# A change to a kernel

A Trainium2 kernel in raw Bass. Each change is traced through the code before it is run; then its result is given, and at the end why.

## The inputs

From the reference program:

~~~python
D_MODEL = 2048
BATCH = 1
SEQ = 256
DEPTH = 1
RMS_EPS = 1e-6
ROPE_THETA = 10000.0
MIX_WIDTH = D_MODEL
HG_WIDTH = MIX_WIDTH // 2
HG_DK = 128
HG_DV = 128
HG_HEADS = HG_WIDTH // HG_DV
HG_CHUNK = 64
NSA_WIDTH = MIX_WIDTH - HG_WIDTH
NSA_DH = 64
NSA_HEADS = NSA_WIDTH // NSA_DH
NSA_KV = 2
NSA_REP = NSA_HEADS // NSA_KV
CMP_LEN = 32
CMP_STRIDE = 16
CMP_HIDDEN = 256
SEL_LEN = 64
SEL_TOP = 16
WINDOW = 512
Q_BLOCK = 128
MEM_LEN = 256
X_HEADS = 4
X_DH = 128
D_FF = ((8 * D_MODEL // 3) + 255) // 256 * 256
IN_SIZES = (HG_HEADS * HG_DK, HG_HEADS * HG_DK, HG_WIDTH, HG_WIDTH,
            NSA_WIDTH,
            NSA_KV * NSA_DH, NSA_KV * NSA_DH,
            NSA_KV * NSA_DH, NSA_KV * NSA_DH,
            NSA_KV * NSA_DH, NSA_KV * NSA_DH,
            NSA_HEADS * 3)
D_IN = sum(IN_SIZES)
kernel_name = "hybrid_hgrn2_nsa_macaron_layer"
~~~

The reference program's inputs, by name, type and shape:

~~~text
x: float32 [1, 256, 2048]
mem: float32 [1, 256, 2048]
positions: int32 [1, 256]
ffn1_norm: float32 [1, 2048]
ffn1_w_gate: float32 [1, 2048, 5632]
ffn1_w_up: float32 [1, 2048, 5632]
ffn1_w_down: float32 [1, 5632, 2048]
mix_norm: float32 [1, 2048]
w_in: float32 [1, 2048, 5936]
hgrn_lb_logits: float32 [2, 1024]
hgrn_out_norm: float32 [1, 1024]
nsa_cmp_pe: float32 [1, 32, 64]
nsa_cmp_k_w1: float32 [1, 2048, 256]
nsa_cmp_k_w2: float32 [1, 256, 64]
nsa_cmp_v_w1: float32 [1, 2048, 256]
nsa_cmp_v_w2: float32 [1, 256, 64]
w_out: float32 [1, 2048, 2048]
xattn_norm: float32 [1, 2048]
mem_norm: float32 [1, 2048]
xattn_wq: float32 [1, 2048, 512]
xattn_wk: float32 [1, 2048, 512]
xattn_wv: float32 [1, 2048, 512]
xattn_wo: float32 [1, 512, 2048]
ffn2_norm: float32 [1, 2048]
ffn2_w_gate: float32 [1, 2048, 5632]
ffn2_w_up: float32 [1, 2048, 5632]
ffn2_w_down: float32 [1, 5632, 2048]
final_norm: float32 [2048]
~~~

## The kernel

This version passes the check below. Parts that the changes do not touch are left out, as marked.

~~~python
from contextlib import ExitStack
import concourse.bass as bass
from concourse import mybir
P = 128
F32 = mybir.dt.float32
F32R = mybir.dt.float32r
I32 = mybir.dt.int32
U8 = mybir.dt.uint8
ALU = mybir.AluOpType
ACT = mybir.ActivationFunctionType
AX_X = mybir.AxisListType.X
D = 2048
SEQ = 256
NT = SEQ // P
MEM = 256
EPS = 1e-6
D_FF = 5632
HG_HEADS, HG_D = 8, 128
HG_W = HG_HEADS * HG_D
NSA_HEADS, NSA_KV, DH = 16, 2, 64
REP = NSA_HEADS // NSA_KV
CMP_LEN, CMP_STRIDE, CMP_HIDDEN = 32, 16, 256
N_CMP = (SEQ - CMP_LEN) // CMP_STRIDE + 1
CPAD = 16
X_HEADS, X_DH = 4, 128
D_IN = 4 * HG_W + NSA_HEADS * DH + 6 * NSA_KV * DH + NSA_HEADS * 3
C_NSA = 4 * HG_W
C_KV = NSA_HEADS * DH
# ... lines 29 to 37 left out
NW = 512
KT_U = 2
SLOTS = 4
KD = D // P
KF = D_FF // P
U_G = KD // KT_U
U_D = KF // KT_U
FF_CHUNKS = D_FF // NW
D_CHUNKS = D // NW
# ... lines 47 to 52 stand in the diff
CMP = -1
MID = ([(g, j) for g in range(5) for j in range(U_G)] + [(5, j) for j in range(6)]
       + [(CMP, j) for j in range(U_G)] + [(5, j) for j in range(6, U_G)]
# ... lines 56 to 72 left out
U_MEMK = U_OUT + U_G * D_CHUNKS
U_XQ = U_MEMK + U_G
U_MEMV = U_XQ + U_G
# ... lines 76 to 82 stand in the diff
GATE2 = -2
XO_GATE = ((0, 0), (0, 1), (1, 0), (1, 1), (2, 0), (2, 1), (GATE2, 0), (GATE2, 1), (3, 0), (3, 1))
assert len(XO_GATE) == U_XOG * D_CHUNKS + 2
U_DN2 = U_GU2 + 2 * U_G * FF_CHUNKS
U_END = U_DN2 + U_D * D_CHUNKS
B_H1 = 0
# ... lines 89 to 93 left out
B_H2 = B_F2N + 4
# ... lines 95 to 98 left out
LEVELS = [1, 2, 4, 8, 16, 32, 64]
CB = 32
N_IN = 5
def layer_program(nc, a, c, out):
    with ExitStack() as ctx:
        def sem(name):
            return ctx.enter_context(nc.semaphore(name))
        arena = ctx.enter_context(nc.sbuf_tensor("arena", [P, 206 * 1024], U8))
        base = (nc.sbuf_base - 206 * 1024 + 63) // 64 * 64
        at = [base]
        def put(name, shape, dt, size=4):
            n = size
            for s in shape[1:]:
                n *= s
# ... lines 113 to 119 stand in the diff
        xt_end = at[0]
        w_raw_at = at[0]
        w_raw = put("w_raw", [P, SLOTS, KT_U, NW], F32)
        w_hi = put("w_hi", [P, SLOTS, KT_U, NW], F32R)
        w_lo = put("w_lo", [P, SLOTS, KT_U, NW], F32R)
# ... lines 125 to 131 stand in the diff
        mem_x = [nc.alloc_sbuf_tensor_at(f"mem_x{i}", [P, NT, NW], F32, offset=keep + 4096 * i) for i in range(2)]
        memt_raw = [nc.alloc_sbuf_tensor_at(f"memt_raw{i}", [P, 4, MEM], F32, offset=keep + 4096 * i) for i in range(2)]
# ... lines 134 to 146 left out
        var = put("var", [P, 6, NT], F32)
        std = put("std", [P, 6, NT], F32)
# ... lines 149 to 154 stand in the diff
        ffT_lo = put("ffT_lo", [P, KF, SEQ], F32R)
        ff_end = at[0]
# ... lines 157 to 183 left out
        gate = place("gate", [P, NT, NSA_HEADS, 3], o2 + 7680)
# ... lines 185 to 225 left out
        psum = ctx.enter_context(nc.psum_tensor("psum", [P, 8, 512], F32))
        pair = [psum[:, 0:2, :], psum[:, 2:4, :]]
        turn = [psum[:, 4:6, :].rearrange("p b (k t) -> p (b k) t", t=SEQ),
                psum[:, 6:8, :].rearrange("p b (k t) -> p (b k) t", t=SEQ)]
        gate2 = psum[:, 6:8, :]
        hturn = [psum[:, 4 + 2 * b:6 + 2 * b, :].rearrange("p b (k t) -> p (b k) t", t=SEQ) for b in range(2)]
# ... lines 232 to 237 stand in the diff
        turn_lo = sem("turn_lo")
        const_loaded = sem("const_loaded")
# ... lines 240 to 244 left out
        mem_sq = sem("mem_sq")
# ... lines 246 to 249 left out
        xs_lo = sem("xs_lo")
        x_loaded = [sem(f"x_loaded{i}") for i in range(4)]
        sq_done = sem("sq_done")
# ... lines 253 to 260 left out
        gate_ready = sem("gate_ready")
        h_ready = sem("h_ready")
        x_ready = sem("x_ready")
# ... lines 264 to 339 left out
        xo_lo = sem("xo_lo")
# ... lines 341 to 347 left out
        fn_loaded = sem("fn_loaded")
        fn_applied = sem("fn_applied")
        out_scaled = sem("out_scaled")
        out_ready = sem("out_ready")
        stored = sem("stored")
# ... lines 353 to 360 stand in the diff
                if not first:
                    sp.wait_ge(w_lo_ready, u - (SLOTS - 1))
                sp.dma_start(w_raw[:, slot, :, 0:src.shape[2]], src).then_inc(w_loaded[slot], 16)
            def load_mem(i):
                sp.dma_start(mem_x[i % 2][:], a["mem"][:, i * NW:(i + 1) * NW].rearrange("(t p) n -> p t n", p=P))\
                  .then_inc(mem_loaded[i % 2], 16)
            def load_memt(i):
                sp.dma_start(memt_raw[i % 2][:], a["memt"][4 * P * i:4 * P * (i + 1), :].rearrange("(k p) t -> p k t", p=P))\
                  .then_inc(memt_loaded[i % 2], 16)
            def load_xt(j):
# ... lines 371 to 413 stand in the diff
                    sp.dma_start(lvl_f32[:], c["lvl_mask"]).then_inc(mask_loaded, 16)
                src = cols(a["cw1"], j, 0, NW) if g == CMP else cols(a["w_in"], j, *IN_GROUPS[g])
                load(U_IN + i, (U_IN + i) % SLOTS, src)
            for i, (n, j) in enumerate(OUT_ORDER):
                u = U_OUT + i
                if i == OUT_NSA + SLOTS:
                    sp.wait_ge(unit_done, U_OUT + OUT_NSA)
# ... lines 421 to 423 left out
            for u0, w in ((U_MEMK, a["wk"]), (U_XQ, a["wq"]), (U_MEMV, a["wv"])):
                for j in range(U_G):
                    if u0 == U_MEMK and j in (0, 2):
                        sp.wait_ge(memt_lo, j // 2 + 1)
                        load_memt(j // 2 + 2)
# ... lines 429 to 440 stand in the diff
                sp.dma_start(out[rows, 0:C_ACT], x[:, t, 0:C_ACT]).then_inc(stored, 16)
                if t == 0:
                    sp.wait_ge(out_scaled, 1)
                    sp.dma_start(out[rows, C_ACT:D - NW], x[:, t, C_ACT:D - NW]).then_inc(stored, 16)
                sp.wait_ge(out_ready, 2 * t + 2)
                sp.dma_start(out[rows, D - NW:], hb[:, t, :]).then_inc(stored, 16)
            sp.wait_ge(stored, 16 * 6)
        @block.scalar
        def _(act):
            chain = [0]
            def link(ins):
                chain[0] += 1
                ins.then_inc(act_step, 1)
                act.wait_ge(act_step, chain[0])
            def split(u, slot, turn_no, first=False):
                act.wait_ge(w_loaded[slot], 16 * turn_no)
                if not first:
                    act.wait_ge(unit_done, u - (SLOTS - 1))
                nc.scalar.activation(w_hi[:, slot], w_raw[:, slot], ACT.Copy).then_inc(w_hi_ready, 1)
# ... lines 460 to 467 left out
            def take(b, pos, dst, kt, scale=None, junk=None):
                act.wait_ge(turned, b + 1)
                if scale is None:
                    nc.scalar.activation(dst[:, kt:kt + 4, :] if isinstance(kt, int) else dst[:, bass.ts(kt[0], 4), :],
                                         turn[pos], ACT.Copy).then_inc(turn_hi, 1)
                    return
                for j in range(4):
                    last = nc.scalar.activation(dst[:, kt + j, :], turn[pos][:, j, :], ACT.Copy,
                                                scale=vec[:, scale + j:scale + j + 1])
                last.then_inc(turn_hi, 1)
# ... lines 478 to 510 left out
            def mem_squares(n):
                act.wait_ge(mem_loaded[n % 2], 16 * (n // 2 + 1))
                for t in range(NT):
                    last = nc.scalar.activation(sg[:, t, :], mem_x[n % 2][:, t, :], ACT.Square,
                                                accum_out=ss[:, N_MEM, t, n:n + 1])
                last.then_inc(mem_sq, 1)
                act.wait_ge(mem_sq, n + 1)
# ... lines 518 to 520 left out
            for j in range(FIRST):
                for k in range(KT_U):
# ... lines 523 to 526 left out
                    kt, last = KT_U * j + k, k == KT_U - 1
                    nc.scalar.activation(xT_hi[:, kt, :], xt_raw[:, kt, :], ACT.Copy,
                                         scale=vec[:, V_F1 + kt:V_F1 + kt + 1]).then_inc(xs_hi if last else first_hi, 1)
                    if j == 0:
                        act.wait_ge(w_loaded[0] if k else w_first, 16)
                    elif k == 0:
                        act.wait_ge(w_loaded[j], 16)
                    nc.scalar.activation(w_hi[:, j, k, :], w_raw[:, j, k, :], ACT.Copy)\
                      .then_inc(w_hi_ready if last else first_hi, 1)
# ... lines 536 to 559 stand in the diff
                                act.wait_ge(x_loaded[X_SQ.index(k)], 16)
                                squares(x, N_F1, X_SQ.index(k))
# ... lines 562 to 584 stand in the diff
                        step(u0 + U_D * n + k)
                        if k == 4:
                            if n == 0:
                                take(b_h + FF_CHUNKS - 1, 0, ffT_hi, KF - 4)
                            elif b_x is not None:
                                take(b_x + n - 1, 0, xT_hi, 4 * (n - 1), s_x + 4 * (n - 1))
# ... lines 591 to 598 stand in the diff
                                act.wait_ge(lb_exp, 1)
                                nc.scalar.activation(lb_w[:, 2:4, :], lb_w[:, 0:2, :], ACT.Exp).then_inc(lb_exp, 1)
# ... lines 601 to 604 left out
                    if b_x is None and n == D_CHUNKS - 1:
                        nc.scalar.activation(std[:, norm, :], rstd[:, N_F2, :], ACT.Sqrt)
                        for t in range(NT):
                            act.wait_ge(fin_ready, t + 1)
                            nc.scalar.activation(sg[:, t, :], x[:, t, n * NW:(n + 1) * NW], ACT.Square,
                                                 accum_out=ss[:, norm, t, n:n + 1]).then_inc(fin_sq, 1)
                            act.wait_ge(fin_var, t + 1)
                            nc.scalar.activation(std[:, norm, t:t + 1], var[:, norm, t:t + 1], ACT.Sqrt).then_inc(fin_std, 1)
                            act.wait_ge(fin_rstd, t + 1)
                            nc.scalar.activation(x[:, t, C_ACT:D - NW], x[:, t, C_ACT:D - NW], ACT.Copy,
                                                 scale=rstd[:, norm, t:t + 1]).then_inc(out_scaled, 1)
                        return
                    act.wait_ge(x_ready, xr + n + 1)
# ... lines 618 to 844 left out
        def _(dve):
            chain = [0]
            def link(ins):
                chain[0] += 1
                ins.then_inc(dve_step, 1)
                dve.wait_ge(dve_step, chain[0])
            def split(u, slot):
                dve.wait_ge(w_hi_ready, u + 1)
                nc.vector.tensor_tensor(w_lo[:, slot], w_raw[:, slot], w_hi[:, slot].bitcast(F32), ALU.subtract)\
                  .then_inc(w_lo_ready, 1)
# ... lines 855 to 873 left out
            def take(b, pos, lo, klo, hi, khi, scale=None):
                dve.wait_ge(turn_hi, b + 1)
                if scale is None:
                    dyn = not isinstance(klo, int)
                    lo_v = lo[:, bass.ts(klo[0], 4), :] if dyn else lo[:, klo:klo + 4, :]
                    hi_v = hi[:, bass.ts(khi[0], 4), :] if dyn else hi[:, khi:khi + 4, :]
                    nc.vector.tensor_tensor(lo_v, turn[pos], hi_v.bitcast(F32), ALU.subtract).then_inc(turn_lo, 1)
                    return
                for j in range(4):
                    last = nc.vector.scalar_tensor_tensor(
                        out=lo[:, klo + j, :], in0=turn[pos][:, j, :], scalar=vec[:, scale + j:scale + j + 1],
                        in1=hi[:, khi + j, :].bitcast(F32), op0=ALU.mult, op1=ALU.subtract)
                last.then_inc(turn_lo, 1)
# ... lines 887 to 919 left out
            def trig_angles():
# ... lines 921 to 933 left out
                nc.vector.tensor_scalar(a2, a2, TWO_PI / 4, None, ALU.add).then_inc(trig_args, 1)
            nc.vector.memset(warm_up[:], 0.0).then_inc(warm_set, 1)
            nc.vector.memset(std[:, N_F1, :], 0.0).then_inc(warm, 1)
            for j in range(FIRST):
                for k in range(KT_U):
                    kt, last = KT_U * j + k, k == KT_U - 1
# ... lines 940 to 943 left out
                    lo = nc.vector.scalar_tensor_tensor(
                        out=xT_lo[:, kt, :], in0=xt_raw[:, kt, :], scalar=vec[:, V_F1 + kt:V_F1 + kt + 1],
                        in1=xT_hi[:, kt, :].bitcast(F32), op0=ALU.mult, op1=ALU.subtract)
                    if last:
                        lo.then_inc(xs_lo, 1)
# ... lines 949 to 951 left out
                    nc.vector.tensor_tensor(w_lo[:, j, k, :], w_raw[:, j, k, :], w_hi[:, j, k, :].bitcast(F32), ALU.subtract)\
                      .then_inc(w_lo_ready if last else first_lo, 1)
# ... lines 954 to 985 stand in the diff
                    last = nc.vector.scalar_tensor_tensor(out=xc, in0=src[:, t, :], scalar=factor, in1=xc,
                                                          op0=ALU.mult, op1=ALU.add)
                last.then_inc(x_ready, 1)
            def ffn_down(u0, b_h, b_x, s_x):
                for n in range(D_CHUNKS):
# ... lines 991 to 1004 left out
                                lower_bound()
                                trig_angles()
# ... lines 1007 to 1018 stand in the diff
            fill(4)
            take(B_MIXN + 3, 0, xT_lo, 12, xT_hi, 12, V_MIX + 12)
# ... lines 1021 to 1025 left out
            for t in range(NT):
                qv = z_n[:, t, 0:C_KV].rearrange("p (h x d) -> p h x d", x=2, d=DH // 2)
                kv = z_n[:, t, C_KV:C_GATE].rearrange("p (a b g x d) -> p a b g x d", a=3, b=2, g=2, x=2)
                for part in range(4):
                    v, n = (qv, NSA_HEADS) if part == 0 else (kv[:, part - 1, 0], NSA_KV)
                    t1, t2 = v[:, :, 0, :], v[:, :, 1, :]
# ... lines 1032 to 1370 left out
        def _(pe):
            def unit(u, slot, hi, khi, lo, klo, dst, width, first, last, by_tile=False):
                if by_tile:
                    pe.wait_ge(first_lo, u + 1)
                else:
                    pe.wait_ge(w_lo_ready, u + 1)
                for kk in range(KT_U):
                    if by_tile and kk:
                        pe.wait_ge(xs_lo, u + 1)
                        pe.wait_ge(w_lo_ready, u + 1)
                    for t in range(NT):
                        ts = slice(t * P, (t + 1) * P)
                        passes = ((hi[:, khi + kk, ts], w_hi), (hi[:, khi + kk, ts], w_lo), (lo[:, klo + kk, ts], w_hi))
                        for n, (act_t, w) in enumerate(passes):
                            mm = nc.tensor.matmul(dst[:, t, 0:width], act_t, w[:, slot, kk, 0:width],
                                                  start=(first and kk == 0 and n == 0),
                                                  stop=(last and kk == KT_U - 1 and n == 2))
                mm.then_inc(unit_done, 1)
            def half_unit(u, k0, dst, t, last):
                if t == 0:
                    pe.wait_ge(w_lo_ready, u + 1)
                ts = slice(t * P, (t + 1) * P)
                for kk in range(KT_U):
                    passes = ((ffT_hi[:, k0 + kk, ts], w_hi), (ffT_hi[:, k0 + kk, ts], w_lo), (ffT_lo[:, k0 + kk, ts], w_hi))
                    for n, (act_t, w) in enumerate(passes):
                        mm = nc.tensor.matmul(dst[:, t, :], act_t, w[:, u % SLOTS, kk, :], start=False,
                                              stop=(last and kk == KT_U - 1 and n == 2))
                if last:
                    mm.then_inc(fin_done, 1)
            def batch(b, pos, src, wait_taken=True):
                if wait_taken:
                    pe.wait_ge(turn_lo, b)
                for j in range(4):
                    for t in range(NT):
                        tr = nc.tensor.transpose(turn[pos][:, j, t * P:(t + 1) * P], src(j, t), ident[:])
                tr.then_inc(turned, 1)
            def x_tiles(n):
                return lambda j, t: x[:, t, (4 * n + j) * P:(4 * n + j + 1) * P]
# ... lines 1409 to 1445 stand in the diff
                        if n == 0 and k == 0:
                            pe.wait_ge(gate_ready, base_c + FF_CHUNKS)
                        if n == 1 and k == 0:
                            pe.wait_ge(h_ready, base_c + FF_CHUNKS)
                        if n >= 2 and k == 0:
                            pe.wait_ge(x_ready, xr + n - 1)
                        if n == 0 and k == U_D - 2:
                            pe.wait_ge(turn_lo, b_h + FF_CHUNKS)
# ... lines 1454 to 1456 left out
                            continue
                        unit(u, u % SLOTS, ffT_hi, 2 * k, ffT_lo, 2 * k, pair[n % 2], NW, k == 0, k == U_D - 1)
# ... lines 1459 to 1465 stand in the diff
            ffn_up(U_GU1, None, B_H1, None, None, 0)
            ffn_down(U_DN1, B_H1, B_MIXN, 0, 0)
            mid = [0]
            def fill(n):
                for _ in range(n):
# ... lines 1471 to 1473 left out
                    if g == CMP:
                        if j == 0:
                            pe.wait_ge(z_ready, 5)
                        pe.wait_ge(w_lo_ready, u + 1)
                        for kk in range(KT_U):
                            for n_, (tok, w) in enumerate(((blk_hi, w_hi), (blk_hi, w_lo), (blk_lo, w_hi))):
                                mm = nc.tensor.matmul(psum[0:66, 0, :], tok[:, 2 * j + kk, :], w[:, u % SLOTS, kk, :],
                                                      start=(j == 0 and kk == 0 and n_ == 0),
                                                      stop=(j == U_G - 1 and kk == KT_U - 1 and n_ == 2))
                        mm.then_inc(unit_done, 1)
# ... lines 1484 to 1840 left out
def constants():
# ... lines 1842 to 1855 left out
    half = DH // 2
# ... lines 1857 to 1866 left out
def kernel(**inputs):
# ... lines 1868 to 1871 left out
    laid = {
        "x": inputs["x"][0], "mem": inputs["mem"][0], "pos": inputs["positions"][0],
        "xt": inputs["x"][0].T, "memt": inputs["mem"][0].T,
# ... lines 1875 to 1888 stand in the diff
        arrays["in_" + name] = np.ascontiguousarray(value)
        given[name] = nc.dram_tensor("in_" + name, arrays["in_" + name].shape,
                                     mybir.dt.from_np(arrays["in_" + name].dtype), kind="ExternalInput").ap()
    for name, value in constants().items():
        arrays["c_" + name] = value
        tables[name] = nc.dram_tensor("c_" + name, value.shape, mybir.dt.from_np(value.dtype),
                                      kind="ExternalInput").ap()
# ... lines 1896 to 1899 left out
~~~

## The check

Each version is built for the chip and then run in the instruction-level simulator with its race detector on. The run must end, and the outputs must be finite and agree with the reference within bounds. A version can fail by a data race, a semaphore race, a deadlock, NaN or inf, wrong values, a read of memory that it has not written, or a refusal by the build. The simulator fills memory that was never written with NaN and refuses most reads of bytes that still belong to an earlier tile. The race detector takes semaphore waits and drains, with what follows from them, as order. Queue order serves between TensorE's matmuls and transposes, except in the row-tile case below; on another engine it does not order a compute instruction's write after an earlier compute instruction's read, whatever the distance. It also counts as data races, when nothing orders them, two engines on one PSUM bank and 32-partition quadrant, reads included; two matmuls from different row tiles of one tiling mode into one bank and quadrant; and two Pool instructions in which different Q7 cores both read or both write the same 16 partitions, the cores being counted from each operand's start partition. A wait on an engine's compute instruction covers its earlier compute instructions. Most reads of SBUF or PSUM bytes last written under another tensor's name are refused, padding included.

## Change 1, to the kernel above

~~~diff
--- before.py
+++ after.py
@@ -47,6 +47,17 @@
 IN_GROUPS = ([(C_NSA + C_KV, NW), (C_NSA + C_KV + NW, D_IN - C_NSA - C_KV - NW),
               (C_NSA, NW), (C_NSA + NW, NW)]
              + [(c, NW) for c in (1024, 1536, 0, 512, 2048, 2560, 3072, 3584)])
+PAIRS = ((0, 1), (2, 3))
+PAIR_AT = (0, 8)
+W_KT = [0] * KD
+for _i, _p in enumerate(PAIR_AT):
+    W_KT[_p], W_KT[_p + 1] = PAIRS[_i]
+_rest = [p for p in range(KD) if p not in PAIR_AT and p - 1 not in PAIR_AT]
+for _kt, _p in enumerate(_rest):
+    W_KT[_p] = 2 * len(PAIRS) + _kt
+U_CH = KD
+MID_EV = PAIR_AT[-1] + 1
+TURN_H = 12
 U_GU1 = 0
 U_DN1 = U_GU1 + 2 * U_G * FF_CHUNKS
 U_IN = U_DN1 + U_D * D_CHUNKS
@@ -76,7 +87,9 @@
 U_XO = U_MEMV + U_G
 U_XOG = X_HEADS // KT_U
 MEMT_AT = (7, 9, 15)
+MEM_SQ = ((0, 14), (0, 15), (1, 10), (1, 11))
 X_AT, X_SQ = (6, 8, 9, 10), (5, 7, 9, 11)
+X_BACK = (13, 15, 17, 19)
 WARM = 16
 FIRST = 2
 U_GU2 = U_XO + U_XOG * D_CHUNKS
@@ -113,7 +126,12 @@
             t = nc.alloc_sbuf_tensor_at(name, shape, dt, offset=at[0])
             at[0] += (n + 31) // 32 * 32
             return t
+        x_at = at[0]
         x = put("x", [P, NT, D], F32)
+        t_f32 = nc.alloc_sbuf_tensor_at("t_f32", [P, 3, NW], F32, offset=x_at)
+        t_lo = nc.alloc_sbuf_tensor_at("t_lo", [P, 3, NW], F32R, offset=x_at)
+        t_hi = nc.alloc_sbuf_tensor_at("t_hi", [P, 3, NW], F32R, offset=x_at + 6144)
+        hid_ff = nc.alloc_sbuf_tensor_at("hid_ff", [P, NT, NW], F32, offset=x_at + 12288)
         at_xT = [at[0]]
         xT_hi = put("xT_hi", [P, KD, SEQ], F32R)
         xT_lo = put("xT_lo", [P, KD, SEQ], F32R)
@@ -125,7 +143,12 @@
         ang_at = at[0]
         sg = put("silu_gate", [P, NT, NW], F32)
         hb = put("ff_hidden", [P, NT, NW], F32)
+        comb = nc.alloc_sbuf_tensor_at("comb", [P, 4, NW], F32, offset=ang_at)
+        s_sum = nc.alloc_sbuf_tensor_at("s_sum", [P, 2, 2, NT, P], F32, offset=ang_at + 4096)
         keep = at[0]
+        s_hi = nc.alloc_sbuf_tensor_at("s_hi", [P, 4, 2, P], F32R, offset=keep)
+        s_f32 = nc.alloc_sbuf_tensor_at("s_f32", [P, 4, 2, P], F32, offset=keep + 4096)
+        s_lo = nc.alloc_sbuf_tensor_at("s_lo", [P, 4, 2, P], F32R, offset=keep + 4096)
         kxT = put("kxT", [P, X_HEADS, MEM], F32)
         vx = put("vx", [P, MEM // P, X_HEADS * X_DH], F32)
         fnorm = nc.alloc_sbuf_tensor_at("final_norm_rows", [P, D], F32, offset=keep)
@@ -149,6 +172,7 @@
         rstd = put("rstd", [P, 6, NT], F32)
         lb_w = put("lb_w", [P, 5, HG_HEADS], F32)
         w2 = put("w2", [P, 2, 2, DH], F32)
+        taken_mark = put("taken_mark", [P, 1], F32)
         at[0] = (at[0] - w_raw_at + 511) // 512 * 512 + w_raw_at
         ff = at[0]
         ffT_hi = put("ffT_hi", [P, KF, SEQ], F32R)
@@ -232,6 +256,18 @@
         w_loaded = [sem(f"w_loaded{i}") for i in range(SLOTS)]
         w_hi_ready = sem("w_hi_ready")
         w_lo_ready = sem("w_lo_ready")
+        t1_ready = sem("t1_ready")
+        t2_ready = sem("t2_ready")
+        t_ready = sem("t_ready")
+        t_hi_ready = sem("t_hi_ready")
+        t_lo_ready = sem("t_lo_ready")
+        s_f32_ready = sem("s_f32_ready")
+        s_hi_ready = sem("s_hi_ready")
+        s_lo_ready = sem("s_lo_ready")
+        p1_copied = sem("p1_copied")
+        combined = sem("combined")
+        c_taken = sem("c_taken")
+        x_saved = sem("x_saved")
         unit_done = sem("unit_done")
         turned = sem("turned")
         turn_hi = sem("turn_hi")
@@ -353,8 +389,9 @@
         block = ctx.enter_context(nc.Block())
         def cols(w, j, c0, width):
             return w[KT_U * P * j:KT_U * P * (j + 1), c0:c0 + width].rearrange("(k p) n -> p k n", p=P)
-        def dyn_cols(w, j, chunk):
-            return w[KT_U * P * j:KT_U * P * (j + 1), bass.ts(chunk, NW)].rearrange("(k p) n -> p k n", p=P)
+        def both(w, kt, chunk):
+            return w[P * kt:P * (kt + 1), bass.ts(chunk, 2 * NW)].rearrange("p (g n) -> p g n", n=NW)
+        x_save = nc.dram_tensor("x_save", (SEQ, D), F32, kind="Internal").ap()
         @block.sync
         def _(sp):
             def load(u, slot, src, first=False):
@@ -371,43 +408,56 @@
                 sp.dma_start(xt_raw[:, KT_U * j:KT_U * j + KT_U, :],
                              a["xt"][KT_U * P * j:KT_U * P * (j + 1), :].rearrange("(k p) t -> p k t", p=P))\
                   .then_inc(xt_loaded[j], 16)
-            def gate_up(u0, wg, wu, k0):
+            def gate_up(u0, w, k0):
                 for k in range(k0, 2 * U_G):
-                    w, j = (wg, wu)[k // U_G], k % U_G
+                    c0, j = k // U_G * NW, k % U_G
                     u = u0 + k
                     if u == 0:
                         for i in range(KT_U):
                             sp.dma_start(xt_raw[:, i, :], a["xt"][P * i:P * (i + 1), :]).then_inc(xt_first[i], 16)
-                            sp.dma_start(w_raw[:, 0, i, :], wg[P * i:P * (i + 1), 0:NW])\
+                            sp.dma_start(w_raw[:, 0, i, :], w[P * i:P * (i + 1), 0:NW])\
                               .then_inc(w_loaded[0] if i else w_first, 16)
                     elif u < U_G:
                         load_xt(u)
                     if u:
-                        load(u, u % SLOTS, cols(w, j, 0, NW), first=u < SLOTS)
+                        load(u, u % SLOTS, cols(w, j, c0, NW), first=u < SLOTS)
                     if not k0 and k in X_AT:
                         n = X_AT.index(k)
                         sp.dma_start(x[:, :, n * NW:(n + 1) * NW],
                                      a["x"][:, n * NW:(n + 1) * NW].rearrange("(t p) n -> p t n", p=P))\
                           .then_inc(x_loaded[n], 16)
                 with sp.Fori(1, FF_CHUNKS) as ch:
-                    for k, w in enumerate((wg, wu)):
-                        for j in range(U_G):
-                            kk = U_G * k + j
-                            load(u0 + 2 * U_G * ch + kk, (u0 + kk) % SLOTS, dyn_cols(w, j, ch))
-            def down(u0, w):
+                    for p in range(U_CH):
+                        load(u0 + U_CH * ch + p, (u0 + p) % SLOTS, both(w, W_KT[p], ch))
+            def down(u0, w, b_h, src):
                 for n in range(D_CHUNKS):
                     for j in range(U_D):
                         u = u0 + U_D * n + j
-                        if u == U_DN1:
+                        if n == 0 and j in X_BACK:
+                            i = X_BACK.index(j)
+                            if i == 0:
+                                sp.wait_ge(unit_done, u0)
+                                sp.wait_ge(turned, b_h + FF_CHUNKS)
+                                if u0 == U_DN2:
+                                    sp.wait_ge(x_saved, 16)
+                            sp.dma_start(x[:, :, i * NW:(i + 1) * NW],
+                                         src[:, i * NW:(i + 1) * NW].rearrange("(t p) n -> p t n", p=P))\
+                              .then_inc(x_loaded[i], 16)
+                        if u == U_DN1 + 10:
+                            sp.wait_ge(unit_done, U_DN1)
                             load_mem(0)
                             load_mem(1)
-                        if u in (U_DN1 + 20, U_DN1 + 21):
-                            sp.wait_ge(mem_sq, u - U_DN1 - 19)
-                            load_mem(u - U_DN1 - 18)
+                        if u in (U_DN1 + 26, U_DN1 + 27):
+                            sp.wait_ge(mem_sq, u - U_DN1 - 25)
+                            load_mem(u - U_DN1 - 24)
+                        if u == U_DN2 + 22:
+                            sp.wait_ge(unit_done, U_DN2)
+                            sp.dma_start(fnorm[:], a["fn"].rearrange("(o n) -> o n", o=1).broadcast_to([P, D]))\
+                              .then_inc(fn_loaded, 16)
                         load(u, u % SLOTS, cols(w, j, n * NW, NW))
             sp.dma_start(vec[:], a["vec"]).then_inc(vec_loaded, 16)
-            gate_up(U_GU1, a["g1"], a["u1"], 0)
-            down(U_DN1, a["d1"])
+            gate_up(U_GU1, a["gu1"], 0)
+            down(U_DN1, a["d1"], B_H1, a["x"])
             for i, (g, j) in enumerate(MID):
                 if i == 2 * U_G:
                     sp.wait_ge(z_ready, 1)
@@ -429,12 +479,9 @@
                     load(u0 + j, (u0 + j) % SLOTS, cols(w, j, 0, NW))
             for i, (n, j) in enumerate(XO_GATE):
                 u = U_XO + i
-                load(u, u % SLOTS, cols(a["g2"], j, 0, NW) if n == GATE2 else cols(a["wo"], j, n * NW, NW))
-            gate_up(U_GU2, a["g2"], a["u2"], 2)
-            sp.wait_ge(xo_lo, 2)
-            sp.dma_start(fnorm[:], a["fn"].rearrange("(o n) -> o n", o=1).broadcast_to([P, D]))\
-              .then_inc(fn_loaded, 16)
-            down(U_DN2, a["d2"])
+                load(u, u % SLOTS, cols(a["gu2"], j, 0, NW) if n == GATE2 else cols(a["wo"], j, n * NW, NW))
+            gate_up(U_GU2, a["gu2"], 2)
+            down(U_DN2, a["d2"], B_H2, x_save)
             for t in range(NT):
                 rows = slice(t * P, (t + 1) * P)
                 sp.wait_ge(out_ready, 2 * t + 1)
@@ -536,24 +583,42 @@
             for j in range(FIRST, SLOTS):
                 split_x(j)
                 split(j, j, 1, first=True)
+            def split_ahead(u0, ch, p, wide, opening=False):
+                u, slot = u0 + U_CH * ch + p + SLOTS, (u0 + p) % SLOTS
+                turn_no = (u0 + p) // SLOTS + 2 + U_CH // SLOTS * ch
+                q = (p + SLOTS) % U_CH
+                i = PAIR_AT.index(q) if q in PAIR_AT else PAIR_AT.index(q - 1) if q - 1 in PAIR_AT else None
+                if not wide or i is None:
+                    split(u, slot, turn_no)
+                    return
+                n_pair = (2 * (FF_CHUNKS - 1) if u0 else 0) + 2 * ch + (-1 if p + SLOTS < U_CH else 1) + i
+                if q in PAIR_AT:
+                    act.wait_ge(t1_ready, n_pair)
+                    split(u, slot, turn_no)
+                    return
+                split(u, slot, turn_no)
+                act.wait_ge(t_ready, n_pair)
+                nc.scalar.activation(t_hi[:], t_f32[:], ACT.Copy).then_inc(t_hi_ready, 1)
             def ffn_up(u0, norm, b_h, b_x3, s_x3, base_c, base_x):
-                def body(ch, first):
-                    for k in range(2 if first and base_c else 0, 2 * U_G):
-                        u = u0 + 2 * U_G * ch + k
-                        if first and k == 4 and b_x3 is not None:
+                base_p = FF_CHUNKS - 1 if u0 else 0
+                def opening():
+                    for k in range(2 if base_c else 0, 2 * U_G):
+                        if k == 4 and b_x3 is not None:
                             take(b_x3, 0, xT_hi, 12, s_x3 + 12)
-                        if first and not base_c and k < U_G - SLOTS:
+                        if not base_c and k < U_G - SLOTS:
                             split_x(SLOTS + k)
-                        split(u + SLOTS, (u0 + k) % SLOTS, (u0 + k) // SLOTS + 2 + (2 * U_G // SLOTS) * ch)
-                        if k == 4 and not first:
-                            take(b_h - 1 + ch, 0, ffT_hi, (ch - 1,))
-                        if first and base_c and k in (2, 3, 5):
+                        split_ahead(u0, 0, k, k + SLOTS >= U_CH, True)
+                        if k == 9:
+                            act.wait_ge(s_f32_ready, 1 + (u0 > 0))
+                            nc.scalar.activation(s_hi[:], s_f32[:], ACT.Copy).then_inc(s_hi_ready, 1)
+                        if base_c and k in (2, 3, 5):
                             n = D_CHUNKS - 1 if k == 5 else k - 1
                             act.wait_ge(x_ready, base_x + n + 1)
                             squares(x, norm, n)
                             if k == 5:
+                                act.dma_start(x_save.rearrange("(t p) n -> p t n", p=P), x[:]).then_inc(x_saved, 16)
                                 root(norm)
-                        if first and not base_c:
+                        if not base_c:
                             if k == 10:
                                 act.dma_start(ident[:], c["ident"]).then_inc(ident_loaded, 16)
                             if k in X_SQ:
@@ -562,23 +627,34 @@
                             if k == 12:
                                 root(norm)
                                 act.wait_ge(rstd_ready, norm + 1)
-                        if k == (U_G - 1 if base_c or not first else U_G + 5):
-                            act.wait_ge(unit_done, u0 + 2 * U_G * ch + U_G)
-                            if first:
-                                if base_c:
-                                    act.wait_ge(h_ready, base_c)
-                            else:
-                                act.wait_ge(h_ready, base_c + ch)
-                            if first and base_c:
+                        if k == (U_G - 1 if base_c else U_G + 5):
+                            act.wait_ge(unit_done, u0 + U_G)
+                            if base_c:
+                                act.wait_ge(h_ready, base_c)
                                 act.wait_ge(rstd_ready, norm + 1)
-                            src = gate2 if first and base_c else pair[0]
+                            src = gate2 if base_c else pair[0]
                             for t in range(NT):
                                 last = nc.scalar.activation(sg[:, t, :], src[:, t, :], ACT.Silu,
                                                             scale=rstd[:, norm, t:t + 1])
                             last.then_inc(gate_ready, 1)
-                body(0, True)
-                with act.Fori(1, FF_CHUNKS) as ch:
+                def body(ch, ending):
+                    for p in range(U_CH):
+                        split_ahead(u0, ch, p, not (ending and p + SLOTS >= U_CH))
+                        if p == MID_EV:
+                            act.wait_ge(unit_done, u0 + U_CH * ch + MID_EV + 1)
+                            act.wait_ge(h_ready, base_c + ch)
+                            nc.scalar.activation(comb[:, 0, :], psum[:, 4, :], ACT.Copy).then_inc(p1_copied, 1)
+                        if p == TURN_H + 1:
+                            take(b_h - 1 + ch, 0, ffT_hi, (ch - 1,))
+                    for t in range(NT):
+                        act.wait_ge(c_taken, 2 * base_c + 2 * ch + t + 1)
+                        last = nc.scalar.activation(comb[:, 2 * t, :], comb[:, 2 * t, :], ACT.Silu,
+                                                    scale=rstd[:, norm, t:t + 1])
+                    last.then_inc(gate_ready, 1)
+                opening()
+                with act.Fori(1, FF_CHUNKS - 1) as ch:
                     body(ch, False)
+                body(FF_CHUNKS - 1, True)
             def ffn_down(u0, norm, b_h, b_x, s_x, xr):
                 for n in range(D_CHUNKS):
                     for k in range(U_D):
@@ -591,8 +667,8 @@
                         if b_x is not None:
                             if n == 1 and k < 8:
                                 load_table(k)
-                            if (n, k) in ((0, 8), (0, 9), (1, 8), (1, 9)):
-                                mem_squares(2 * n + k - 8)
+                            if (n, k) in MEM_SQ:
+                                mem_squares(MEM_SQ.index((n, k)))
                             if (n, k) == (1, 14):
                                 root(N_MEM)
                             if (n, k) == (2, 10):
@@ -954,32 +1030,111 @@
             for j in range(FIRST, SLOTS):
                 split_x(j)
                 split(j, j)
+            def split_ahead(u0, ch, p, wide, opening=False):
+                u, slot = u0 + U_CH * ch + p + SLOTS, (u0 + p) % SLOTS
+                turn_no = (u0 + p) // SLOTS + 2 + U_CH // SLOTS * ch
+                q = (p + SLOTS) % U_CH
+                i = PAIR_AT.index(q) if q in PAIR_AT else PAIR_AT.index(q - 1) if q - 1 in PAIR_AT else None
+                if not wide or i is None:
+                    split(u, slot)
+                    return
+                n_pair = (2 * (FF_CHUNKS - 1) if u0 else 0) + 2 * ch + (-1 if p + SLOTS < U_CH else 1) + i
+                if q not in PAIR_AT:
+                    split(u, slot)
+                    dve.wait_ge(t_hi_ready, n_pair)
+                    nc.vector.tensor_tensor(t_lo[:], t_f32[:], t_hi[:].bitcast(F32), ALU.subtract).then_inc(t_lo_ready, 1)
+                    return
+                next_slot = (slot + 1) % SLOTS
+                b11, b12, b21, b22 = (w_raw[:, x_, g, :] for x_ in (slot, next_slot) for g in range(2))
+                t3, t2, t4 = (t_f32[:, n, :] for n in range(3))
+                if not opening:
+                    dve.wait_ge(unit_done, u0 + U_CH * ch + PAIR_AT[i - 1] + 2)
+                dve.wait_ge(w_loaded[slot], 16 * turn_no)
+                dve.wait_ge(w_loaded[next_slot], 16 * ((u0 + p + 1) // SLOTS + 2 + U_CH // SLOTS * ch))
+                nc.vector.tensor_tensor(t3, b22, b12, ALU.subtract)
+                nc.vector.tensor_tensor(b12, b12, b11, ALU.subtract).then_inc(t1_ready, 1)
+                dve.wait_ge(t1_ready, n_pair)
+                nc.vector.tensor_tensor(t2, b22, b12, ALU.subtract).then_inc(t2_ready, 1)
+                dve.wait_ge(t2_ready, n_pair)
+                nc.vector.tensor_tensor(t4, b21, t2, ALU.subtract).then_inc(t_ready, 1)
+                split(u, slot)
+            def token_forms(nth):
+                if nth == 0:
+                    dve.wait_ge(xs_lo, U_G)
+                x4 = [w[:, PAIRS[0][0]:PAIRS[0][0] + 4, :].bitcast(F32) for w in (xT_hi, xT_lo)]
+                link(nc.vector.tensor_tensor(s_sum[:].rearrange("p i k t s -> p (i k) (t s)"), *x4, ALU.add))
+                a11, a21, a12, a22 = (s_sum[:, :, k, t, :] for k in range(2) for t in range(NT))
+                s1, s2, s3, s4 = (s_f32[:, n] for n in range(4))
+                link(nc.vector.tensor_tensor(s1, a21, a22, ALU.add))
+                nc.vector.tensor_tensor(s3, a11, a21, ALU.subtract)
+                link(nc.vector.tensor_tensor(s2, s1, a11, ALU.subtract))
+                nc.vector.tensor_tensor(s4, a12, s2, ALU.subtract).then_inc(s_f32_ready, 1)
             def ffn_up(u0, norm, b_h, b_x3, s_x3, base_c, sq):
-                def body(ch, first):
-                    for k in range(2 if first and base_c else 0, 2 * U_G):
-                        u = u0 + 2 * U_G * ch + k
-                        if first and k == 4 and b_x3 is not None:
+                nth = 1 if u0 else 0
+                base_e = 3 * (FF_CHUNKS - 1) * nth
+                def products(out, up, gate):
+                    for t in range(NT):
+                        last = nc.vector.scalar_tensor_tensor(
+                            out=out[:, t, :], in0=up(t), scalar=rstd[:, norm, t:t + 1],
+                            in1=gate(t), op0=ALU.mult, op1=ALU.mult)
+                    return last
+                def opening():
+                    for k in range(2 if base_c else 0, 2 * U_G):
+                        if k == 4 and b_x3 is not None:
                             take(b_x3, 0, xT_lo, 12, xT_hi, 12, s_x3 + 12)
-                        if first and not base_c and k < U_G - SLOTS:
+                        if not base_c and k < U_G - SLOTS:
                             split_x(SLOTS + k)
-                        split(u + SLOTS, (u0 + k) % SLOTS)
-                        if first and k == (5 if base_c else 12):
+                        if k == U_CH - SLOTS:
+                            dve.wait_ge(sq_done, sq)
+                            if base_c:
+                                dve.wait_ge(x_saved, 16)
+                        split_ahead(u0, 0, k, k + SLOTS >= U_CH, True)
+                        if k == 8:
+                            token_forms(nth)
+                        if k == 10:
+                            dve.wait_ge(s_hi_ready, nth + 1)
+                            nc.vector.tensor_tensor(s_lo[:], s_f32[:], s_hi[:].bitcast(F32), ALU.subtract)\
+                              .then_inc(s_lo_ready, 1)
+                        if k == (5 if base_c else 12):
                             variance(norm, sq)
                             inverse(norm)
-                        if k == 4 and not first:
+                    dve.wait_ge(unit_done, u0 + U_CH)
+                    dve.wait_ge(gate_ready, base_c + 1)
+                    if b_h:
+                        dve.wait_ge(turned, b_h)
+                    last = products(hid_ff, lambda t: pair[1][:, t, :], lambda t: sg[:, t, :])
+                    last.then_inc(h_ready, 1)
+                    nc.vector.memset(taken_mark[:], 0.0).then_inc(c_taken, 2)
+                def body(ch, ending):
+                    for p in range(U_CH):
+                        split_ahead(u0, ch, p, not (ending and p + SLOTS >= U_CH))
+                        if p == MID_EV:
+                            dve.wait_ge(unit_done, u0 + U_CH * ch + MID_EV + 1)
+                            dve.wait_ge(p1_copied, (FF_CHUNKS - 1) * nth + ch)
+                            nc.vector.tensor_tensor(comb[:, 2, :], psum[:, 5, :], comb[:, 0, :], ALU.add).then_inc(combined, 1)
+                        if p == MID_EV + 1:
+                            dve.wait_ge(combined, base_e + 3 * ch - 2)
+                            nc.vector.tensor_tensor(comb[:, 1:3, :], psum[:, 6:8, :],
+                                                    comb[:, 2, :].unsqueeze(1).broadcast_to([P, 2, NW]), ALU.add)\
+                              .then_inc(combined, 1)
+                        if p == MID_EV + 2:
+                            dve.wait_ge(combined, base_e + 3 * ch - 1)
+                            nc.vector.tensor_tensor(comb[:, 3, :], psum[:, 6, :], comb[:, 2, :], ALU.add).then_inc(combined, 1)
+                        if p == TURN_H + 1:
                             take(b_h - 1 + ch, 0, ffT_lo, (ch - 1,), ffT_hi, (ch - 1,))
-                    dve.wait_ge(unit_done, u + 1)
+                    dve.wait_ge(combined, base_e + 3 * ch)
+                    dve.wait_ge(unit_done, u0 + U_CH * ch + U_CH)
+                    for t in range(NT):
+                        c2 = comb[:, 2 * t:2 * t + 2, :]
+                        nc.vector.tensor_tensor(c2, psum[:, 2 * t:2 * t + 2, :], c2, ALU.add).then_inc(c_taken, 1)
                     dve.wait_ge(gate_ready, base_c + 1 + ch)
-                    if not first or b_h:
-                        dve.wait_ge(turned, b_h + ch)
-                    for t in range(NT):
-                        last = nc.vector.scalar_tensor_tensor(
-                            out=hb[:, t, :], in0=pair[1][:, t, :], scalar=rstd[:, norm, t:t + 1],
-                            in1=sg[:, t, :], op0=ALU.mult, op1=ALU.mult)
+                    dve.wait_ge(turned, b_h + ch)
+                    last = products(hid_ff, lambda t: comb[:, 2 * t + 1, :], lambda t: comb[:, 2 * t, :])
                     last.then_inc(h_ready, 1)
-                body(0, True)
-                with dve.Fori(1, FF_CHUNKS) as ch:
+                opening()
+                with dve.Fori(1, FF_CHUNKS - 1) as ch:
                     body(ch, False)
+                body(FF_CHUNKS - 1, True)
             def residual(src, n, factor):
                 for t in range(NT):
                     xc = x[:, t, n * NW:(n + 1) * NW]
@@ -1007,12 +1162,14 @@
                     if b_x is None and n == D_CHUNKS - 1:
                         dve.wait_ge(sq_done, 20 - 1)
                         dve.wait_ge(fn_loaded, 16)
+                        dve.wait_ge(x_loaded[n], 48)
                         for t in range(NT):
                             nc.vector.tensor_tensor(x[:, t, 0:D - NW], x[:, t, 0:D - NW], fnorm[:, 0:D - NW], ALU.mult)\
                               .then_inc(fn_applied, 1)
                     if b_x is None and n == D_CHUNKS - 1:
                         return
                     dve.wait_ge(unit_done, u0 + U_D * (n + 1))
+                    dve.wait_ge(x_loaded[n], 32 if u0 == U_DN1 else 48)
                     residual(pair[n % 2], n, 0.5)
             ffn_up(U_GU1, N_F1, B_H1, None, None, 0, 4)
             ffn_down(U_DN1, B_H1, B_MIXN, V_MIX)
@@ -1409,37 +1566,85 @@
             pe.wait_ge(warm_set, 1)
             for i in range(WARM):
                 nc.tensor.matmul(turn[1][:, 3, P:SEQ], warm_up[:], warm_up[:], start=True, stop=True)
+            def product(bank, form_hi, form_lo, m_hi, m_lo, first, last):
+                for n, (act_t, w) in enumerate(((form_hi, m_hi), (form_hi, m_lo), (form_lo, m_hi))):
+                    mm = nc.tensor.matmul(psum[:, bank, :], act_t, w, start=(first and n == 0), stop=(last and n == 2))
+                return mm
+            def tokens(kt, t):
+                return xT_hi[:, kt, t * P:(t + 1) * P], xT_lo[:, kt, t * P:(t + 1) * P]
+            def both_unit(u, slot, kt, opens, last):
+                pe.wait_ge(w_lo_ready, u + 1)
+                for t in range(NT):
+                    for g in range(2):
+                        mm = product(2 * t + g, *tokens(kt, t), w_hi[:, slot, g, :], w_lo[:, slot, g, :],
+                                     opens and 2 * t + g == 3, last)
+                mm.then_inc(unit_done, 1)
+            def pair_units(u, slot, i, n_pair, taken):
+                ka, kb = PAIRS[i]
+                nxt = (slot + 1) % SLOTS
+                first, last = i == 0, i == len(PAIRS) - 1
+                def form(n):
+                    return s_hi[:, n, i, :], s_lo[:, n, i, :]
+                def half(sl, g):
+                    return w_hi[:, sl, g, :], w_lo[:, sl, g, :]
+                def made(n):
+                    return t_hi[:, n, :], t_lo[:, n, :]
+                pe.wait_ge(w_lo_ready, u + 1)
+                product(4, *tokens(ka, 0), *half(slot, 0), first, last)
+                product(6, *form(0), *half(slot, 1), first, last)
+                pe.wait_ge(t_lo_ready, n_pair)
+                product(7, *form(2), *made(0), first, last)
+                product(5, *form(1), *made(1), first, last).then_inc(unit_done, 1)
+                pe.wait_ge(w_lo_ready, u + 2)
+                if first:
+                    pe.wait_ge(c_taken, taken - 1)
+                product(0, *tokens(kb, 0), *half(nxt, 0), first, False)
+                product(1, *form(3), *half(nxt, 1), first, False)
+                if first:
+                    pe.wait_ge(c_taken, taken)
+                product(2, *tokens(kb, 1), *made(2), first, False).then_inc(unit_done, 1)
             def ffn_up(u0, b_x, b_h, b_x3, free_b, base_c):
-                def body(ch, first):
-                    for k in range(2 if first and base_c else 0, 2 * U_G):
+                nth = 1 if u0 else 0
+                def opening():
+                    for k in range(2 if base_c else 0, 2 * U_G):
                         g, j = k // U_G, k % U_G
-                        if first and FIRST <= k < U_G and b_x is None:
+                        if FIRST <= k < U_G and b_x is None:
                             pe.wait_ge(xs_lo, j + 1)
-                        if first and g == 0 and j % 2 == 0:
+                        if g == 0 and j % 2 == 0:
                             if b_x is not None:
                                 pe.wait_ge(turn_lo, b_x + j // 2 + 1)
-                        if not first:
-                            if k == 0:
-                                pe.wait_ge(gate_ready, base_c + ch)
-                            if k == U_G:
-                                pe.wait_ge(h_ready, base_c + ch)
-                        elif b_x is not None and k == U_G:
+                        if b_x is not None and k == U_G:
                             pe.wait_ge(*free_b)
                         elif k == 2 * U_G - 1:
                             pe.wait_ge(ident_loaded, 16)
-                        unit(u0 + 2 * U_G * ch + k, (u0 + k) % SLOTS, xT_hi, 2 * j, xT_lo, 2 * j,
-                             gate2 if first and base_c and g == 0 else pair[g], NW, j == 0, j == U_G - 1,
-                             by_tile=first and not base_c and k < FIRST)
-                        if k == 3:
-                            if not first:
-                                pe.wait_ge(h_ready, base_c + ch)
-                                batch(b_h - 1 + ch, 0, lambda j, t: hb[:, t, j * P:(j + 1) * P], False)
-                            elif b_x3 is not None:
-                                pe.wait_ge(x_ready, 12)
-                                batch(b_x3, 0, x_tiles(3))
-                body(0, True)
+                        unit(u0 + k, (u0 + k) % SLOTS, xT_hi, 2 * j, xT_lo, 2 * j,
+                             gate2 if base_c and g == 0 else pair[g], NW, j == 0, j == U_G - 1,
+                             by_tile=not base_c and k < FIRST)
+                        if k == 3 and b_x3 is not None:
+                            pe.wait_ge(x_ready, 12)
+                            batch(b_x3, 0, x_tiles(3))
+                    pe.wait_ge(s_lo_ready, nth + 1)
+                    pe.wait_ge(gate_ready, base_c + 1)
+                    if b_h:
+                        pe.wait_ge(turn_lo, b_h)
+                def body(ch):
+                    for p in range(U_CH):
+                        u, slot = u0 + U_CH * ch + p, (u0 + p) % SLOTS
+                        if p in PAIR_AT:
+                            i = PAIR_AT.index(p)
+                            pair_units(u, slot, i, 2 * (FF_CHUNKS - 1) * nth + 2 * ch - 1 + i, 2 * base_c + 2 * ch)
+                        elif p - 1 not in PAIR_AT:
+                            both_unit(u, slot, W_KT[p], p == PAIR_AT[0] + 2, p == U_CH - 1)
+                        if p == TURN_H:
+                            pe.wait_ge(p1_copied, (FF_CHUNKS - 1) * nth + ch)
+                            pe.wait_ge(combined, 3 * (FF_CHUNKS - 1) * nth + 3 * ch - 2)
+                            pe.wait_ge(h_ready, base_c + ch)
+                            batch(b_h - 1 + ch, 0, lambda j, t: hid_ff[:, t, j * P:(j + 1) * P], False)
+                    pe.wait_ge(combined, 3 * (FF_CHUNKS - 1) * nth + 3 * ch)
+                    pe.wait_ge(turn_lo, b_h + ch)
+                opening()
                 with pe.Fori(1, FF_CHUNKS) as ch:
-                    body(ch, False)
+                    body(ch)
             def ffn_down(u0, b_h, b_x, base_c, xr):
                 for n in range(D_CHUNKS):
                     for k in range(U_D):
@@ -1459,7 +1664,7 @@
                         if k == 3:
                             if n == 0:
                                 pe.wait_ge(h_ready, base_c + FF_CHUNKS)
-                                batch(b_h + FF_CHUNKS - 1, 0, lambda j, t: hb[:, t, j * P:(j + 1) * P])
+                                batch(b_h + FF_CHUNKS - 1, 0, lambda j, t: hid_ff[:, t, j * P:(j + 1) * P])
                             elif b_x is not None:
                                 pe.wait_ge(x_ready, xr + n)
                                 batch(b_x + n - 1, 0, x_tiles(n - 1))
@@ -1875,14 +2080,15 @@
         "vec": np.concatenate([inputs[name].reshape(-1, P) for name in (
             "ffn1_norm", "mix_norm", "xattn_norm", "mem_norm", "ffn2_norm", "hgrn_lb_logits", "nsa_cmp_pe",
             "hgrn_out_norm")]).T,
-        "g1": inputs["ffn1_w_gate"][0], "u1": inputs["ffn1_w_up"][0],
+        "gu1": np.stack([inputs[f"ffn1_w_{w}"][0].reshape(D, FF_CHUNKS, NW) for w in ("gate", "up")], 2).reshape(D, -1),
         "d1": inputs["ffn1_w_down"][0], "w_in": inputs["w_in"][0],
         "cw1": np.concatenate([inputs["nsa_cmp_k_w1"][0], inputs["nsa_cmp_v_w1"][0]], axis=1),
         "kw2": inputs["nsa_cmp_k_w2"][0], "vw2": inputs["nsa_cmp_v_w2"][0],
         "w_out": inputs["w_out"][0],
         "wq": inputs["xattn_wq"][0], "wk": inputs["xattn_wk"][0], "wv": inputs["xattn_wv"][0],
-        "wo": inputs["xattn_wo"][0], "g2": inputs["ffn2_w_gate"][0],
-        "u2": inputs["ffn2_w_up"][0], "d2": inputs["ffn2_w_down"][0], "fn": inputs["final_norm"],
+        "wo": inputs["xattn_wo"][0],
+        "gu2": np.stack([inputs[f"ffn2_w_{w}"][0].reshape(D, FF_CHUNKS, NW) for w in ("gate", "up")], 2).reshape(D, -1),
+        "d2": inputs["ffn2_w_down"][0], "fn": inputs["final_norm"],
     }
     arrays, given, tables = {}, {}, {}
     for name, value in laid.items():
~~~

### Trace

1. Hunks in the diff's order.
 - Constants: PAIRS, PAIR_AT=(0,8), W_KT, U_CH=16, MID_EV=9, TURN_H=12, MEM_SQ, X_BACK.
 - Aliases on x: t_f32 and t_lo at +0, t_hi at +6144, hid_ff at +12288. Aliases comb on sg/hb, s_sum on hb; s_hi, s_f32, s_lo on keep. taken_mark is new.
 - Twelve new semaphores.
 - SP: one kt per gate-and-up load (`both`), x reloaded in `down`, fnorm and mem loads moved, x_save in DRAM.
 - ACT: split_ahead, opening/body, comb[:,0] copy, Silu in place, x_save store.
 - DVE: split_ahead with T forms, token_forms, combination of banks 4-7 and 0-3, x_loaded waits.
 - PE: product, both_unit, pair_units, new body.
 - Inputs gu1 and gu2 interleaved by chunk.

2. Layout. x takes 2*2048*4 = 16384 bytes; t_f32/t_lo 6144, t_hi 6144, hid_ff 4096 end exactly at 16384. comb is 8192 bytes, the size of sg plus hb. s_hi and s_f32 are 4096 each, filling the 8192 of keep. taken_mark adds 32 bytes before a 512 rounding; the total cannot be formed from what is printed.

3. Input order. `reshape(D, FF_CHUNKS, NW)` stacked at axis 2 gives chunk, gate/up, n. `both` takes 1024 columns at chunk ch: g=0 gate, g=1 up. The opening uses `c0 = k // U_G * NW`, chunk 0. This agrees.

4. Algebra. For one pair: B11, B12 are gate and up of ka, B21, B22 of kb. `a11, a21, a12, a22` follow k outer, t inner, which fits. S1=A21+A22, S2=S1-A11, S3=A11-A21, S4=A12-S2; T1=B12-B11, T2=B22-T1, T3=B22-B12, t4=B21-T2. Banks: 4=A11B11, 6=S1T1, 7=S3T3, 5=S2T2, 0=A12B21, 1=S4B22, 2=A22(B21-T2). comb[2]=P1+P6, then comb[1]=that+P5, comb[2]=that+P7, comb[3]=comb[2]+P5. Adding banks 0..3 gives C11, C12, C21, C22 with the right signs. The values are right if every access lands in order.

5. Accumulation starts. Banks 4-7 and 0-2 start at i=0. Bank 3 starts at p=2, where `opens and 2 * t + g == 3` holds only for it. The stops are at i=1 for banks 4-7 and p=15 for 0-3. Closed.

6. n_pair counts. Opening p=12: 0+1+0=1. Body ch=1: p=4 gives 2-1+1=2, p=12 gives 3. ch=10, p=4 gives 20; its last four are plain because of `ending`. PE uses 2*ch-1+i: 1, 2, ..., 20. FFN2 adds 20. turn_no for u is u//4+1, which agrees, and so does the next slot's.

7. PSUM reuse. Does chunk 2 overwrite banks 4-7 too early? PE ends each body with `combined` 3*ch and `turn_lo` b_h+ch. Batch at p=12 writes banks 4-5 after `p1_copied` ch and `combined` 3ch-2, when both have been read; DVE then reads 6-7, other banks. Banks 0-2 wait c_taken 2*base_c+2*ch, minus one for 0 and 1. The opening adds 2 at the memset behind `products`; `gate_ready` covers the opening gate. Closed.

8. comb reuse. ACT rewrites comb[:,0] after `h_ready` base_c+ch, behind the previous products. DVE's comb[:,2] write waits p1_copied, which carries that h_ready. Before the first comb write over s_sum, DVE has waited s_hi_ready, which follows s_f32_ready. The middle instruction reads and writes comb[:,2] at the same element, and comb[1] is filled first, so its values hold.

9. x region. t_f32 is first written at k=12 after `sq_done`, and in FFN2 after `x_saved` 16; the x_tiles(3) transposes are followed by take at k=4. SP reloads x after `unit_done` u0 and `turned` b_h+11, so t and hid_ff reads are over. All of x is rewritten under its own name. DVE waits 32, then 48. Closed.

10. Liveness. At q=0 DVE waits for the next slot's load of u+1, which needs w_lo_ready u-2, and DVE has already split u-1. At p=12 it waits unit_done for p=9, whose weights were split at p=5. ACT's wait on t1_ready follows DVE's `sq_done`, raised by ACT earlier. SP's wait for `turned` at j=13 lies after the loads for k=0..3. No cycle.

11. t buffers across pairs. DVE waits `unit_done` at PAIR_AT[i-1]+2: 2 at p=4, 10 at p=12. The opening has no earlier t. Those units' PE waits carry ACT's t_hi read and DVE's t_lo. t_lo over t_f32 waits t_hi_ready, which follows t_ready, so the earlier DVE read of t2 by t4 is ordered too. Closed.

12. Now the first two T instructions of one pair, on DVE:
 `nc.vector.tensor_tensor(t3, b22, b12, ALU.subtract)`
 `nc.vector.tensor_tensor(b12, b12, b11, ALU.subtract).then_inc(t1_ready, 1)`
 b12 is w_raw[:, slot, 1, :], 2048 bytes per partition. The first reads it, the second writes it. Does anything between them order the write after the read? The waits ahead are on unit_done and w_loaded, before both. The next wait, `dve.wait_ge(t1_ready, n_pair)`, comes after the write. The first instruction raises no semaphore, and there is no drain. Queue order on an engine other than TensorE is not taken as order for a write after an earlier read.

13. Does a wider reading of the hardware rescue it? The Trainium skill's VectorE page describes a drain between ops, but warns that it is a start-to-start gap, not a data-visibility fence, and that an op not held may start earlier. That is no ordering the detector accepts.

14. When it is met: opening of FFN1, k=12, q=0, slot 0, w_raw[:, 0, 1, :]. It recurs for all 40 pairs. The following steps are ordered: `t2` waits t1_ready, `t4` waits t2_ready, ACT's split waits t1_ready. So the write to b12 is the one step of this chain without a wait in front of it.

15. token_forms for comparison: s_sum is linked, s1 is linked, s3 and s2 are covered by the link on s2, s4 ends in s_f32_ready. No write there falls on an unfinished read. In `products`, hid_ff is a new output freed by `turned` b_h+ch.

16. Weighing. Algebra, counts, banks and liveness hold on the printed lines. A lesser doubt is `then_inc(c_taken, 2)` on a compute instruction, a builder matter the printed lines do not settle. The unordered read and overwrite of b12 on VectorE stands on every schedule and is met in the first chunk. The forecast is a data race there.

Verdict before the run: it fails with a data race (chance of passing: 14 in 100).

### Result

The version passed the check. It also gave the right result on a Trainium2 chip.

## Why change 1 passed

A near version failed with a data race:

~~~text
RaceCondition: Single-core race (core 0)
READ(comb_61) without proper synchronization with prior op WRITE(comb_61) which is DVE instruction #383, but this READ is only synchronized with DVE instructions through #382.
Prior Instruction I-3585 : DVE TensorTensor wait:S[combined]>=29 out=[dt.float32@comb_61_set+1536:[[2048, 128], [1, 512]]] in=[dt.float32@psum_set+3072:[[4096, 128], [1, 512]], dt.float32@comb_61_set+1024:[[2048, 128], [1, 512]]] op=AluOpType.add  update:S[combined]++1
[cut]
~~~

From that version to this one:

~~~diff
--- before.py
+++ after.py
@@ -48,5 +48,5 @@
               (C_NSA, NW), (C_NSA + NW, NW)]
              + [(c, NW) for c in (1024, 1536, 0, 512, 2048, 2560, 3072, 3584)])
-PAIRS = ((12, 13), (14, 15))
+PAIRS = ((0, 1), (2, 3))
 PAIR_AT = (0, 8)
 W_KT = [0] * KD
@@ -55,5 +55,5 @@
 _rest = [p for p in range(KD) if p not in PAIR_AT and p - 1 not in PAIR_AT]
 for _kt, _p in enumerate(_rest):
-    W_KT[_p] = _kt
+    W_KT[_p] = 2 * len(PAIRS) + _kt
 U_CH = KD
 MID_EV = PAIR_AT[-1] + 1
@@ -1123,4 +1123,5 @@
                         if p == TURN_H + 1:
                             take(b_h - 1 + ch, 0, ffT_lo, (ch - 1,), ffT_hi, (ch - 1,))
+                    dve.wait_ge(combined, base_e + 3 * ch)
                     dve.wait_ge(unit_done, u0 + U_CH * ch + U_CH)
                     for t in range(NT):
~~~

The riskiest access is the DVE addition at the end of each FFN body. It reads `comb[:, 2 * t:2 * t + 2, :]`, and at t=1 that includes `comb[:, 3, :]`, written at p == MID_EV + 2 = 11 by the same engine. The deciding line is `dve.wait_ge(combined, base_e + 3 * ch)`. The rule comes from the message, and the Trainium skill's VectorE page agrees: queue order does not make a same-engine read-after-write safe.

The near version lacked that line. Its prior instruction waits `combined`>=29, which fits 3*ch-1 with base_e 0 and ch=10, the `ending` body. It writes `comb_61` at +1536, which is `comb[:, 3, :]`, from bank 6 (+3072) and `comb[:, 2, :]`. The read is likely the t=1 addition. The remaining `unit_done` wait reaches DVE only through PE's wait for the p=15 weights. Those were split at p=11, just before the blamed write, which likely explains "#383" against "#382". In earlier trips the split at p=12 waits on `t1_ready` and `t2_ready`, raised by later DVE instructions, and so covers the write. The `ending` body skips that path. The PAIRS edit is not tied to this message.

The trace in hindsight. Steps 12, 14 and 16 went wrong. Together they call the write in `nc.vector.tensor_tensor(b12, b12, b11, ALU.subtract)` a certain race with the read in `nc.vector.tensor_tensor(t3, b22, b12, ALU.subtract)`. No printed wait stands between them, and the stated check does not count queue order for a write after a read. The run nevertheless accepted the pair. The printed code does not say why.

Step 13 took a warning measured on read-after-write as if it settled this opposite case. On the chip, the skill gives VectorE a strict FIFO and no 2-port mode for `tensor_tensor`. Both instructions walk `b12` in the same order, so the earlier reads likely stay ahead; the chip result was right.

Step 8 traced `comb` without naming `dve.wait_ge(combined, base_e + 3 * ch)`. It also did not follow the `ending` body, where the `t1_ready` cover disappears. Step 15's sweep did not visit that read either.

To carry over. Where a peeled last trip skips waits that the loop trips make, recheck every same-engine VectorE read of a freshly written buffer in that trip. Keep read-after-write evidence apart from a write that follows a read in the same element order.
